# A change to a kernel

A Trainium2 kernel in Tile for eight cores. Each change is traced through the code before it is run; then its result is given, and at the end why.

## The inputs

From the reference program:

~~~python
D_MODEL = 1024
BATCH = 1
SEQ = 2048
DEPTH = 1
DEC_BATCH = 1
DEC_SEQ = 512
PAST_LEN = 128
HEAD_DIM = 64
A_HEADS = 8
A_WIDTH = A_HEADS * HEAD_DIM
B_HEADS = 4
B_QK_WIDTH = 2 * B_HEADS * HEAD_DIM
B_WIDTH = B_HEADS * 2 * HEAD_DIM
D_MIX = A_WIDTH + B_WIDTH
IN_SPLITS = (A_WIDTH, A_WIDTH, A_WIDTH, A_WIDTH, B_QK_WIDTH, B_QK_WIDTH, B_WIDTH, B_WIDTH)
D_IN_PROJ = A_WIDTH * 4 + B_QK_WIDTH * 2 + B_WIDTH * 2
DILATED_PATTERNS = ((128, 1), (512, 4), (2048, 16))
BAND_BLOCK = 64
DENSE_Q_BLOCK = 128
ROPE_THETA = 500000.0
ROPE_DIM = HEAD_DIM // 4
NORM_EPS = 1e-6
MASK_VALUE = -1e30
kernel_name = "hybrid_dilated_diff_encoder"
_drawn_inputs = setup_float32
def setup_float32(seed: int = 0) -> dict:
    key = jax.random.key(0)
    ks = jax.random.split(key, 16)
    f32 = jnp.float32
    return {
        "x_prompt": jax.random.normal(ks[0], (BATCH, SEQ, D_MODEL), f32),
        "x_sample": jax.random.normal(ks[1], (DEC_BATCH, DEC_SEQ, D_MODEL), f32),
        "c_prompt": jax.random.normal(ks[2], (BATCH, D_MODEL), f32),
        "c_sample": jax.random.normal(ks[3], (DEC_BATCH, D_MODEL), f32),
        "w_in": jax.random.normal(ks[4], (DEPTH, D_MODEL, D_IN_PROJ), f32) * D_MODEL ** -0.5,
        "w_out": jax.random.normal(ks[5], (DEPTH, D_MIX, D_MODEL), f32) * D_MIX ** -0.5,
        "g_pre": 1.0 + 0.02 * jax.random.normal(ks[6], (DEPTH, D_MODEL), f32),
        "g_post": 1.0 + 0.02 * jax.random.normal(ks[7], (DEPTH, D_MODEL), f32),
        "w_ada": jax.random.normal(ks[8], (DEPTH, D_MODEL, 3 * D_MODEL), f32) * (0.5 * D_MODEL ** -0.5),
        "b_ada": 0.01 * jax.random.normal(ks[9], (DEPTH, 3 * D_MODEL), f32),
        "lam_q1": 0.1 * jax.random.normal(ks[10], (DEPTH, HEAD_DIM), f32),
        "lam_k1": 0.1 * jax.random.normal(ks[11], (DEPTH, HEAD_DIM), f32),
        "lam_q2": 0.1 * jax.random.normal(ks[12], (DEPTH, HEAD_DIM), f32),
        "lam_k2": 0.1 * jax.random.normal(ks[13], (DEPTH, HEAD_DIM), f32),
        "g_sub": 1.0 + 0.02 * jax.random.normal(ks[14], (DEPTH, 2 * HEAD_DIM), f32),
    }
def setup_float32(seed=0):
    import zlib
    import numpy as np
    out = dict(_drawn_inputs(seed))
    spreads = {}
    factors = {'g_pre': 6.734,
     'g_post': 8.0,
     'b_ada': 3.918,
     'lam_q1': 8.0,
     'lam_q2': 3.569,
     'g_sub': 8.0}
    for name, (base, spread) in spreads.items():
        noise = np.random.default_rng([zlib.crc32(name.encode()), seed]).standard_normal(out[name].shape)
        drawn = base * np.exp(spread * noise) if base else spread * noise
        out[name] = __import__('jax').numpy.asarray(drawn.astype(out[name].dtype))
    for name, factor in factors.items():
        out[name] = (out[name] * factor).astype(out[name].dtype)
    return out
def setup_inputs():
    return {k: jnp.asarray(v).astype(jnp.bfloat16) for k, v in setup_float32(0).items()}
~~~

## The kernel

This version passes the check below. Parts that the changes do not touch are left out, as marked.

~~~python
import math
import numpy as np
import concourse.bass as bass
import concourse.tile as tile
from concourse import mybir
F32 = mybir.dt.float32
BF = mybir.dt.bfloat16
HF = mybir.dt.float16
ALU = mybir.AluOpType
ACT = mybir.ActivationFunctionType
AX = mybir.AxisListType
GROUP = [list(range(8))]
D = 1024
NT = 20
PO = 256
SO = 256 + 2048 + 256 + 64
PADDED = SO + 512 + 64
EPS = 1e-6
NEG = -1e30
SCALE = 0.125
def input_shard_spec():
    return {
        "w_ada": (None, None, ("core_a", "core_b", "hbm")),
        "b_ada": (None, ("core_a", "core_b", "hbm")),
    }
def _rope_tables():
    half = 8
    inv = 500000.0 ** (-np.arange(half, dtype=np.float32) / np.float32(half))
    inv = inv.astype(np.float32)
    out = np.zeros((128, NT, 32), np.float32)
    i = np.arange(128)
    for t in range(NT):
        if t < 16:
            pos = 1024 * (t // 8) + 512 * (i // 64) + 64 * (t % 8) + i % 64
        else:
            pos = 128 * (t - 16) + i
        ang = pos.astype(np.float32)[:, None] * inv[None, :]
        c, s = np.cos(ang), np.sin(ang)
        out[:, t, 0:8] = c
        out[:, t, 8:16] = c
        out[:, t, 16:24] = -s
        out[:, t, 24:32] = s
    return out
def _masks():
    import ml_dtypes
    n = np.arange(128)[:, None]
    c = np.arange(256)[None, :]
    m = np.zeros((128, 1152), np.float32)
    m[:, 0:256] = np.where((c >= n) & (c <= n + 128), 0.0, NEG)
    c = c[:, :128]
    band = np.abs(c - n) <= 64
    same = (c - n) % 4 == 0
    m[:, 256:384] = np.where(band, 0.0, NEG)
    m[:, 384:512] = np.where(band | same, 0.0, NEG)
    m[:, 512:640] = band.astype(np.float32) + same.astype(np.float32)
    for j in (640, 896):
        m[:, j:j + 128] = np.where(n >= c, 0.0, NEG)
        m[:, j + 128:j + 256] = np.where(n <= c, 0.0, NEG)
    return m.astype(ml_dtypes.bfloat16)
def kernel(tc, ins, outs):
    nc = tc.nc
    V, S, G, T, Y = nc.vector, nc.scalar, nc.gpsimd, nc.tensor, nc.sync
    lam_init = 0.8 - 0.6 * math.exp(0.0)
    import contextlib
    with contextlib.ExitStack() as st:
        P1 = st.enter_context(tc.tile_pool(name="const", bufs=1))
        W2 = st.enter_context(tc.tile_pool(name="work", bufs=2))
        PB = st.enter_context(tc.tile_pool(name="psb", bufs=2, space=bass.MemoryType.PSUM))
        PX = st.enter_context(tc.tile_pool(name="psx", bufs=2, space=bass.MemoryType.PSUM))
        PS = st.enter_context(tc.tile_pool(name="pss", bufs=2, space=bass.MemoryType.PSUM))
        early = contextlib.ExitStack()
        PE_ = early.enter_context(tc.tile_pool(name="early", bufs=1))
        WE = early.enter_context(tc.tile_pool(name="earlywork", bufs=2))
        DR = st.enter_context(tc.tile_pool(name="dr", bufs=1, space=bass.MemoryType.DRAM))
        st.enter_context(nc.allow_non_contiguous_dma(reason="small strided loads"))
        pid = nc.partition_id()
        xp, xs = ins["x_prompt"], ins["x_sample"]
        crow = PE_.tile([16, 128], BF, name="crow")
        S.dma_start(crow[0:8, :], ins["c_prompt"][0].rearrange("(k p) -> k p", p=128))
        S.dma_start(crow[8:16, :], ins["c_sample"][0].rearrange("(k p) -> k p", p=128))
        wada = PE_.tile([128, 8, 384], BF, name="wada")
        Y.dma_start(wada[:], ins["w_ada"][0].rearrange("(k p) c -> p k c", p=128))
        xo = PE_.tile([128, 3, D], BF, name="xo")
        rows = (128, 128, 64)
        def xrow(c):
            return xp[0, bass.ds(pid * 64 + 512 * c, 64), :] if c < 4 else xs[0, bass.ds(pid * 64, 64), :]
        Y.dma_start(xo[0:64, 1, :], xrow(2))
        Y.dma_start(xo[64:128, 1, :], xrow(3))
        Y.dma_start(xo[0:64, 2, :], xrow(4))
        Y.dma_start(xo[0:64, 0, :], xrow(0))
        Y.dma_start(xo[64:128, 0, :], xrow(1))
        bada = P1.tile([2, 384], BF, name="bada")
        Y.dma_start(bada[:], ins["b_ada"][0:1, :].to_broadcast([2, 384]))
        gpre = PE_.tile([8, 128], BF, name="gpre")
        Y.dma_start(gpre[:], ins["g_pre"][0].rearrange("(k p) -> k p", p=128))
        w_r = ins["w_in"][0].rearrange("(k p) c -> p k c", p=128)
        wq = PE_.tile([128, 8, 256], BF, name="wq")
        for j, seg in enumerate((0, 512, 2048, 2560)):
            Y.dma_start(wq[:, :, 64 * j:64 * j + 64], w_r[:, :, bass.ds(pid * 64 + seg, 64)])
        idf = P1.tile([128, 128], F32, name="idf")
        G.memset(idf[:], 0.0)
        G.affine_select(out=idf[:], in_=idf[:], compare_op=ALU.not_equal, fill=1.0, base=0,
                        pattern=[[-1, 128]], channel_multiplier=1)
        idh = P1.tile([128, 128], HF, name="idh")
        V.tensor_copy(idh[:], idf[:])
        idb = P1.tile([128, 128], BF, name="idb")
        V.tensor_copy(idb[:], idf[:])
        mhalf = P1.tile([128, 4], F32, name="mhalf")
        G.memset(mhalf[:], -0.5)
        modall = PE_.tile([2, 8, 384], F32, name="modall")
        halla = PE_.tile([128, 8, 8, 128], HF, name="halla")
        hallb = PE_.tile([128, 8, 8, 192], HF, name="hallb")
        vrecv = P1.tile([128, 8, 3, 194], BF, name="vrecv")
        recv0 = P1.tile([128, 8, 192], BF, name="recv0")
        recv1 = P1.tile([128, 8, 192], BF, name="recv1")
        recv2 = P1.tile([64, 8, 192], BF, name="recv2")
        og = [DR.tile([1024, D], BF, name="og%d" % j) for j in range(2)]
        hb_f = hallb[:].rearrange("p s k t -> p s (k t)")
        ha_f = halla[:].rearrange("p s k t -> p s (k t)")
        vr_f = vrecv[:].rearrange("p r t f -> p r (t f)")
        block = contextlib.ExitStack()
        cc = block.enter_context(tc.collective(
            replica_groups=GROUP, sems=11,
            shared_outs=[modall[:], hb_f, ha_f, vr_f, recv0[:], recv1[:], recv2[:], og[0][:, :], og[1][:, :]]))
        sems = list(cc.sems)
        def send(out_t, in_t, **pattern):
            rs = sems.pop(0)
            inc = cc.remote_dma_broadcast_einops(out_t, in_t, remote_sem=rs, **pattern)
            return lambda: cc.wait_inc(rs, inc, acquire=[out_t])
        high = contextlib.ExitStack()
        high.enter_context(tc.high_priority())
        cth = P1.tile([16, 128], F32, name="cth")
        S.activation(cth[:], crow[:], ACT.Tanh, scale=0.5)
        csil = P1.tile([16, 128], HF, name="csil")
        V.scalar_tensor_tensor(csil[:], cth[:], 1.0, crow[:], op0=ALU.add, op1=ALU.mult)
        ps = PS.tile([128, 16], HF, name="ps", tag="sm")
        T.transpose(ps[:], csil[:], idh[0:16, 0:16])
        cT = P1.tile([128, 16], HF, name="cT")
        V.tensor_copy(cT[:], ps[:])
        psm = PS.tile([2, 384], F32, name="psm", tag="sm")
        for k in range(8):
            T.matmul(psm[:], cT[:, k::8], wada[:, k, :], start=(k == 0), stop=(k == 7))
        mod = P1.tile([2, 384], F32, name="mod")
        V.scalar_tensor_tensor(mod[:], psm[:], 0.5, bada[:], op0=ALU.mult, op1=ALU.add)
        send(modall[:], mod[:], repeat="R p f -> S p R f")()
        high.close()
        wv = P1.tile([128, 8, D], BF, name="wv", tag="wgv")
        for n, c in enumerate((1024, 3072)):
            V.tensor_copy(wv[0:1, 0, 512 * n:512 * n + 1], mod[0:1, 0:1])
            Y.dma_start(wv[:, :, 512 * n:512 * n + 512], w_r[:, :, c:c + 512])
        rt_d = nc.inline_tensor(_rope_tables(), name="rope_tables")
        rt = PE_.tile([128, NT, 32], F32, name="rt")
        V.tensor_copy(rt[0:1, 0, 0:1], mod[0:1, 0:1])
        Y.dma_start(rt[:], rt_d[:, :, :])
        mk_d = nc.inline_tensor(_masks(), name="dil_masks")
        mk = P1.tile([128, 1152], BF, name="mk")
        Y.dma_start(mk[:], mk_d[:, :])
        mW, mF, mH, cH = mk[:, 0:256], mk[:, 256:384], mk[:, 384:512], mk[:, 512:640]
        mK = mk[:, 640:1152]
        high.enter_context(tc.high_priority())
        xn = PE_.tile([128, 3, D], HF, name="xn")
        for j in (1, 2, 0):
            r = rows[j]
            junk = W2.tile([128, D], BF, name="junk", tag="junk")
            ss = W2.tile([128, 1], F32, name="ss")
            S.activation(junk[0:r, :], xo[0:r, j, :], ACT.Square, accum_out=ss[0:r, :])
            V.tensor_scalar(ss[0:r, :], ss[0:r, :], 1.0 / D, EPS, op0=ALU.mult, op1=ALU.add)
            G.tensor_tensor(ss[0:r, :], ss[0:r, :], mhalf[0:r, 0:1], op=ALU.pow)
            V.tensor_scalar(xn[0:r, j, :], xo[0:r, j, :], ss[0:r, :], None, op0=ALU.mult)
        modf = modall[:].rearrange("s r f -> s (r f)")
        psg = PS.tile([128, 8], BF, name="psg", tag="sm")
        T.transpose(psg[:], gpre[:], idb[0:8, 0:8])
        gpT = P1.tile([128, 8], F32, name="gpT")
        V.tensor_copy(gpT[:], psg[:])
        psa = PS.tile([128, 16, 2], F32, name="psa", tag="sm")
        for k in range(16):
            T.transpose(psa[:, k, :], modf[:, 128 * k:128 * k + 128], idf[0:2, 0:2])
        sh = P1.tile([128, 8, 2], F32, name="sh")
        V.tensor_copy(sh[:], psa[:, 0:8, :])
        sc = P1.tile([128, 8, 2], F32, name="sc")
        V.scalar_tensor_tensor(sc[:], psa[:, 8:16, :], 1.0, gpT[:].unsqueeze(2).to_broadcast([128, 8, 2]),
                               op0=ALU.add, op1=ALU.mult)
        hTa = P1.tile([128, 8, 128], HF, name="hTa")
        hTb = P1.tile([128, 8, 192], HF, name="hTb")
        dst = {0: (hTa, 0, 0), 1: (hTb, 0, 0), 2: (hTb, 128, 1)}
        def own_h(j):
            r = rows[j]
            ht, off, sq = dst[j]
            pt = PS.tile([128, 8, 128], HF, name="pt", tag="sm")
            for k in range(8):
                T.transpose(pt[:, k, 0:r], xn[0:r, j, 128 * k:128 * k + 128], idh[0:r, 0:r])
            for k in range(8):
                if k % 2:
                    S.activation(ht[:, k, off:off + r], pt[:, k, 0:r], ACT.Identity,
                                 bias=sh[:, k, sq:sq + 1], scale=sc[:, k, sq:sq + 1])
                else:
                    V.tensor_scalar(ht[:, k, off:off + r], pt[:, k, 0:r], sc[:, k, sq:sq + 1],
                                    sh[:, k, sq:sq + 1], op0=ALU.mult, op1=ALU.add)
# ... lines 199 to 205 left out
        high.close()
        vsend = PE_.tile([128, 8, 3, 194], BF, name="vsend")
# ... lines 208 to 210 left out
        for j in (1, 2, 0):
            r = rows[j]
            ht, off, sq = dst[j]
            pv = PB.tile([128, 2, 512], F32, name="pv", tag="big")
# ... lines 215 to 223 left out
        lowQA = P1.tile([128, 2560], HF, name="lowQA")
        lowKA = P1.tile([128, PADDED], HF, name="lowKA")
        upQA = P1.tile([128, 2560], HF, name="upQA")
        upKA = P1.tile([128, PADDED], HF, name="upKA")
        lowQB = P1.tile([128, 2560], HF, name="lowQB")
        lowKB = P1.tile([128, 2560], HF, name="lowKB")
        upQB = P1.tile([128, 2560], HF, name="upQB")
        upKB = P1.tile([128, 2560], HF, name="upKB")
        for tl in (lowQA, lowKA, lowQB, lowKB):
# ... lines 233 to 239 left out
        def project(g):
            t0 = 4 * g
            qk = WE.tile([128, 4, 256], HF, name="qk")
            pp = PB.tile([128, 4, 256], F32, name="pp", tag="big")
            for u in range(4):
                for k in range(8):
                    kw = dict(start=(k == 0), stop=(k == 7))
                    if g < 4:
                        h = halla if g < 2 else hallb
                        T.matmul(pp[:, u, :], h[:, (t0 + u) % 8, k, 0:128], wq[:, k, :], **kw)
                    else:
                        for hh in range(2):
                            T.matmul(pp[64 * hh:64 * hh + 64, u, :], hallb[:, 2 * u + hh, k, 128:192], wq[:, k, :], **kw)
                if u % 2:
                    S.copy(qk[:, u - 1:u + 1, :], pp[:, u - 1:u + 1, :])
            x = qk[:].rearrange("p t (h e) -> p t h e", h=4)
            t1 = WE.tile([128, 4, 4, 16], F32, name="t1")
            t2 = WE.tile([128, 4, 4, 16], F32, name="t2")
            cs = rt[:, t0:t0 + 4, :].unsqueeze(2)
            G.tensor_tensor(t1[:], x[:, :, :, 0:16], cs[:, :, :, 0:16].to_broadcast([128, 4, 4, 16]), op=ALU.mult)
            G.tensor_tensor(t2[:, :, :, 0:8], x[:, :, :, 8:16], cs[:, :, :, 16:24].to_broadcast([128, 4, 4, 8]), op=ALU.mult)
            G.tensor_tensor(t2[:, :, :, 8:16], x[:, :, :, 0:8], cs[:, :, :, 24:32].to_broadcast([128, 4, 4, 8]), op=ALU.mult)
            G.tensor_tensor(x[:, :, :, 0:16], t1[:], t2[:], op=ALU.add)
            def tokview(tl, off, rows_):
                if g == 4:
                    return tl[rows_, off + (0 if off else 2048):][:, 0:512]
                w = tl[rows_, off:off + 2048].rearrange("p (c r i) -> p c r i", c=4, r=8)
                return w[:, 2 * (g // 2):2 * (g // 2) + 2, 4 * (g % 2):4 * (g % 2) + 4, :]
            lo, up = slice(0, 64), slice(64, 128)
            ka = PO if g < 4 else SO
            for a, (lq, uq, lk, uk) in enumerate(((lowQA, upQA, lowKA, upKA), (lowQB, upQB, lowKB, upKB))):
                tp = PS.tile([128, 4, 128], HF, name="tp", tag="sm")
                for u in range(4):
                    T.transpose(tp[:, u, :], qk[:, u, 128 * a:128 * a + 128], idh[:])
                def src(rows_, plain):
                    if g == 4 or plain:
                        return tp[rows_].rearrange("p a b -> p (a b)")
                    return tp[rows_].rearrange("p r (h i) -> p h r i", h=2)
                q_lo, q_up = tokview(lq, 0, lo), tokview(uq, 0, up)
                if a == 0:
                    k_lo, k_up, plain = tokview(lk, ka, lo), tokview(uk, ka, up), False
                else:
                    k_lo, k_up, plain = lk[lo, 512 * g:512 * g + 512], uk[up, 512 * g:512 * g + 512], True
                V.tensor_copy(q_lo, src(lo, False))
                S.copy(k_up, src(up, plain))
                if g < 4:
                    for hh in range(2):
                        Y.dma_start(q_up[:, hh], q_lo[:, hh])
                else:
                    Y.dma_start(q_up, q_lo)
                if g < 4 and not plain:
                    for hh in range(2):
                        Y.dma_start(k_lo[:, hh], k_up[:, hh])
                else:
                    Y.dma_start(k_lo, k_up)
        vB = lambda seq, kk: vBs[:, kk, :] if seq else vrecv[:, kk % 8, kk // 8, 65:194]
        project(4)
        zer = P1.tile([128, 5, 65], BF, name="zer")
        G.memset(zer[:], 0.0)
        vd = DR.tile([PADDED, 65], BF, name="vd")
# ... lines 300 to 303 left out
        vsd = DR.tile([512, 129], BF, name="vsd")
        vBs = P1.tile([128, 4, 129], BF, name="vBs")
        def values():
            for t in range(2):
                for h in range(2):
                    c = PO + 1024 * t + 512 * h
                    Y.dma_start(vd[c:c + 512, :].rearrange("(r i) d -> i r d", i=64),
                                vrecv[64 * h:64 * h + 64, :, t, 0:65])
            Y.dma_start(vd[SO:SO + 512, :].rearrange("(r i) d -> i r d", i=64), vrecv[0:64, :, 2, 0:65])
            Y.dma_start(vsd[:, :].rearrange("(r i) d -> i r d", i=64), vrecv[0:64, :, 2, 65:194])
            Y.dma_start(vBs[:], vsd[:, :].rearrange("(c p) d -> p c d", p=128))
        for g in (2, 3, 0, 1):
            project(g)
        wg = P1.tile([128, 8, D], BF, name="wg", tag="wgv")
        V.tensor_copy(wg[0:1, 0, 0:1], hTa[0:1, 0, 0:1])
        V.tensor_copy(wg[0:1, 0, 512:513], hTa[0:1, 0, 0:1])
        Y.dma_start(wg[:, :, 0:512], w_r[:, :, 1536:2048])
        Y.dma_start(wg[:, :, 512:1024], w_r[:, :, 3584:4096])
        lamv = P1.tile([128, 4, 64], BF, name="lamv")
        for j, n in enumerate(("lam_q1", "lam_k1", "lam_q2", "lam_k2")):
            Y.dma_start(lamv[:, j, :], ins[n][0:1, :].to_broadcast([128, 64]))
        gsT = P1.tile([128, 1], BF, name="gsT")
        Y.dma_start(gsT[:], ins["g_sub"][0].unsqueeze(1))
        gpost = P1.tile([128, D], BF, name="gpost")
        Y.dma_start(gpost[:], ins["g_post"][0:1, :].to_broadcast([128, D]))
        gd = DR.tile([2, D], F32, name="gd")
        Y.dma_start(gd[:, :], modf[:, 2048:3072])
        early.close()
        PL = st.enter_context(tc.tile_pool(name="late", bufs=1, reuse_waits="tile"))
        WF = st.enter_context(tc.tile_pool(name="fin", bufs=1, reuse_waits="tile"))
        WE3 = st.enter_context(tc.tile_pool(name="pework", bufs=6, reuse_waits="tile"))
        WL = st.enter_context(tc.tile_pool(name="latework", bufs=2, reuse_waits="tile"))
        vd1 = PL.tile([128, 17, 65], BF, name="vd1")
        vd4 = PL.tile([128, 5, 4, 65], BF, name="vd4")
        vd16 = PL.tile([128, 16, 65], BF, name="vd16")
        vs1 = PL.tile([128, 5, 65], BF, name="vs1")
        vs4 = PL.tile([128, 4, 65], BF, name="vs4")
        gg = PL.tile([128, 2, D], F32, name="gg")
        def late_loads():
            Y.dma_start(vd1[:], vd[PO - 64:PO - 64 + 17 * 128, :].rearrange("(c p) d -> p c d", p=128))
            Y.dma_start(vd4[:].rearrange("p c r d -> p c (r d)"),
                        vd[0:2560, :].rearrange("(c i r) d -> i c (r d)", c=5, r=4))
            Y.dma_start(vd16[:].rearrange("p r d -> p (r d)"), vd[PO:PO + 2048, :].rearrange("(j r) d -> j (r d)", r=16))
            Y.dma_start(vs1[:], vd[SO - 64:SO - 64 + 5 * 128, :].rearrange("(c p) d -> p c d", p=128))
            Y.dma_start(vs4[:].rearrange("p r d -> p (r d)"), vd[SO:SO + 512, :].rearrange("(j r) d -> j (r d)", r=4))
            for i, (r, sq) in enumerate(((slice(0, 128), 0), (slice(0, 64), 0), (slice(64, 128), 1))):
                n = r.stop - r.start
                s = min(i, 1)
                Y.dma_start(gg[r, s, :], gd[sq:sq + 1, :].to_broadcast([n, D]))
            for s in range(2):
                G.tensor_tensor(gg[:, s, :], gg[:, s, :], gpost[:], op=ALU.mult)
        def cols(base, start, n, step):
            a = base + start
            return slice(a, a + (n - 1) * step + 1, step)
        def qtiles(seq):
            groups = []
            if seq == 0:
# ... lines 361 to 370 left out
        QO = (0, 2048)
        KO = (PO, SO)
        def qsel(tl, seq, kind, d):
            b = d.get("b", 0)
            return tl[:, cols(QO[seq], d["r"] + 128 * b * d["dil"], 128, d["dil"])]
        def ksel(tl, seq, kind, d, start, n):
            return tl[:, cols(KO[seq], d["r"] + start * d["dil"], n, d["dil"])]
        def dil_max(seq):
            nb = 16 if seq == 0 else 4
            np_ = 3 - seq
            m = P1.tile([128, np_ * nb], F32, name="mA%d" % seq)
            for kind, grp in qtiles(seq):
                w = 256 if kind == "W" else 128
                pm = PB.tile([128, 2, 512], F32, name="pm", tag="big")
# ... lines 385 to 399 left out
                for i, d in enumerate(grp):
# ... lines 401 to 407 left out
                    jk = W2.tile([128, 256], BF, name="jk")
# ... lines 409 to 411 left out
            pr = PS.tile([np_ * nb, 128], F32, name="pr", tag="sm")
            T.transpose(pr[:], m[:], idf[:])
            mr = P1.tile([np_ * nb, 128], F32, name="mr%d" % seq)
            V.tensor_copy(mr[:], pr[:])
            md = DR.tile([np_ * nb, 128], F32, name="md%d" % seq)
            Y.dma_start(md[:, :], mr[:])
            mt = P1.tile([nb, 3, 128], F32, name="mt%d" % seq)
# ... lines 419 to 424 left out
            m2 = P1.tile([nb, 128], F32, name="m2%d" % seq)
# ... lines 426 to 432 left out
            mh = P1.tile([nb, 128], HF, name="mh%d" % seq)
            V.tensor_scalar(mh[:], m2[:], -1.0, None, op0=ALU.mult)
            mrow = DR.tile([nb, 128], HF, name="mrow%d" % seq)
            Y.dma_start(mrow[:, :], mh[:])
            Y.dma_start(lowQA[64:65, QO[seq]:QO[seq] + 128 * nb], mrow[:, :].rearrange("a b -> (a b)").unsqueeze(0))
        sends = [PL.tile([64, 8, 192], BF, name="send%d" % c) for c in range(5)]
        recvs = [recv0[0:64], recv0[64:128], recv1[0:64], recv2[:], recv1[64:128]]
        def scores(blocks, mask):
            pm = PX.tile([128, 512], F32, name="px", tag="ex")
            pe = WE3.tile([128, 512], BF, name="pe")
            T.matmul(pm[:], idb[:], mask, start=True, stop=False, skip_group_check=True)
            for k, q, o, n in blocks:
                T.matmul(pm[:, o:o + n], k, q, start=False, stop=True, skip_group_check=True)
            S.activation(pe[:], pm[:], ACT.Exp, scale=SCALE)
            return pe
        def dil_chunk(a):
            seq = 1 if a == 4 else 0
            q0 = 512 * a
            jobs = []
            for dil in (1, 4):
                if seq and dil == 4:
                    break
                for i in range(4):
                    if i % 2 == 0:
                        bl, jb = [], []
                    b, r = (4 * a + i, 0) if dil == 1 else (a, i)
                    if seq:
                        b, r = i, 0
                    qs = lowQA[:, cols(q0, 128 * i if dil == 1 else i, 128, dil)]
                    for u in range(2):
                        o = 256 * (i % 2) + 128 * u
                        s0 = 128 * b - 64 + 128 * u
                        bl.append((lowKA[:, cols(KO[seq], r + s0 * dil, 128, dil)], qs, o, 128))
                        vt = vs1[:, b + u, :] if seq else (vd1[:, b + u, :] if dil == 1 else vd4[:, b + u, r, :])
                        oc = slice(128 * i, 128 * i + 128) if dil == 1 else slice(i, 512, 4)
                        jb.append((vt, o, 128, oc))
                    if i % 2:
                        pe = scores(bl, mK)
                        jobs += [(pe,) + j for j in jb]
            bl, jb = [], []
            if seq == 0:
                for r in range(16):
                    bl.append((lowKA[:, cols(KO[0], r, 128, 16)], lowQA[:, cols(q0, r, 32, 16)], 32 * r, 32))
                    jb.append((vd16[:, r, :], 32 * r, 32, slice(r, 512, 16)))
                pe = scores(bl, mF[:, 32 * a:32 * a + 32].unsqueeze(1).to_broadcast([128, 16, 32]))
            else:
                for r in range(4):
                    bl.append((lowKA[:, cols(KO[1], r, 128, 4)], lowQA[:, cols(q0, r, 128, 4)], 128 * r, 128))
                    jb.append((vs4[:, r, :], 128 * r, 128, slice(r, 512, 4)))
                pe = scores(bl, mH.unsqueeze(1).to_broadcast([128, 4, 128]))
                pv = pe[:, 0:512].rearrange("p (a n) -> p a n", n=128)
                V.tensor_tensor(pv, pv, cH.unsqueeze(1).to_broadcast([128, 4, 128]), op=ALU.mult)
            jobs += [(pe,) + j for j in jb]
            po = PS.tile([65, 512], F32, name="po", tag="sm")
            for i, (p, vt, o, n, oc) in enumerate(jobs):
                T.matmul(po[:, oc], vt, p[:, o:o + n], start=(i == 0), stop=(i == len(jobs) - 1), skip_group_check=True)
            ob = WL.tile([65, 512], F32, name="ob")
            S.copy(ob[:], po[:])
            pt = PS.tile([128, 4, 65], F32, name="pot", tag="sm")
            for u in range(4):
                T.transpose(pt[:, u, :], ob[:, 128 * u:128 * u + 128], idf[0:65, 0:65])
            rc = W2.tile([128, 4, 1], F32, name="rc4")
            V.reciprocal(rc[:], pt[:, :, 64:65])
            for h in range(2):
                r = slice(64 * h, 64 * h + 64)
                V.tensor_tensor(sends[a][:, h::2, 0:64], pt[r, :, 0:64], rc[r].to_broadcast([64, 4, 64]), op=ALU.mult)
        def dense_max(a):
            c0 = 512 * a
            ng = P1.tile([128, 4], F32, name="ng%d" % a)
            if a < 4:
                mx = W2.tile([128, 4, 2], F32, name="mx")
                for hh in (1, 0):
                    for u in range(4):
                        q = slice(c0 + 128 * u, c0 + 128 * u + 128)
                        pm = PB.tile([128, 2, 512], F32, name="pm", tag="big")
                        T.matmul(pm[:, 0, :], lowQB[0:64, q], lowKB[0:64, 1024 * hh:1024 * hh + 512], start=True, stop=True)
                        T.matmul(pm[:, 1, :], upQB[64:128, q], upKB[64:128, 1024 * hh + 512:1024 * hh + 1024], start=True, stop=True)
                        V.tensor_reduce(mx[:, u, hh:hh + 1], pm[:].rearrange("p a b -> p (a b)"), axis=AX.X, op=ALU.max)
                V.tensor_reduce(ng[:], mx[:], axis=AX.X, op=ALU.max, negate=True)
            else:
                for u in range(0, 4, 2):
                    q = slice(c0 + 128 * u, c0 + 128 * u + 128)
                    q2 = slice(c0 + 128 * u + 128, c0 + 128 * u + 256)
                    pm = PB.tile([128, 2, 512], F32, name="pm", tag="big")
                    T.matmul(pm[:, 0, :], lowQB[0:64, q], lowKB[0:64, 2048:2560], start=True, stop=True)
                    T.matmul(pm[:, 1, :], upQB[64:128, q2], upKB[64:128, 2048:2560], start=True, stop=True)
                    V.tensor_reduce(ng[:, u:u + 2], pm[:], axis=AX.X, op=ALU.max, negate=True)
            pr = PS.tile([1, 512], F32, name="prb", tag="sm")
            for u in range(4):
                T.transpose(pr[:, 128 * u:128 * u + 128], ng[:, u:u + 1], idf[:])
            S.copy(lowQB[64:65, c0:c0 + 512], pr[:])
        def dense_attend(a):
            seq = 1 if a == 4 else 0
            c0 = 512 * a
            k0, nk = (2048, 4) if seq else (0, 16)
            pt = WL.tile([128, 16, 512], BF, name="PT")
            for kk in range(nk):
                pm = PX.tile([128, 512], F32, name="px", tag="ex")
                T.matmul(pm[:], lowKB[:, k0 + 128 * kk:k0 + 128 * kk + 128],
                         lowQB[:, c0:c0 + 512], start=True, stop=True)
                S.activation(pt[:, kk, :], pm[:], ACT.Exp, scale=SCALE)
            for u in range(4):
                po = PS.tile([128, 129], F32, name="pob", tag="sm")
                for kk in range(nk):
                    T.matmul(po[:], pt[:, kk, 128 * u:128 * u + 128], vB(seq, kk), start=(kk == 0), stop=(kk == nk - 1))
                rc = W2.tile([128, 1], F32, name="rc")
                V.reciprocal(rc[:], po[:, 128:129])
                V.tensor_scalar(sends[a][:, 2 * u, 64:192], po[0:64, 0:128], rc[0:64, :], None, op0=ALU.mult)
                S.activation(sends[a][:, 2 * u + 1, 64:192], po[64:128, 0:128], ACT.Copy, scale=rc[64:128, :])
        def exchange(a):
            send(recvs[a], sends[a][:], rearrange="R P S F -> S P R F")()
        GT = P1.tile([128, 8, 320], BF, name="GT")
        gs8 = P1.tile([128, 1], F32, name="gs8")
        nlam = P1.tile([128, 1], F32, name="nlam")
        def gates(fts):
            for f in fts:
                pg = PS.tile([128, 320], F32, name="pg", tag="sm")
# ... lines 550 to 553 left out
                th = W2.tile([128, 320], F32, name="th")
# ... lines 555 to 560 left out
        def lam():
            V.tensor_scalar(gs8[:], gsT[:], 0.5 * (1.0 - lam_init), None, op0=ALU.mult)
            lt = P1.tile([128, 2, 64], F32, name="lt")
            V.tensor_tensor(lt[:], lamv[:, 0::2, :], lamv[:, 1::2, :], op=ALU.mult)
            l2 = P1.tile([128, 2], F32, name="l2")
            V.tensor_reduce(l2[:], lt[:], axis=AX.X, op=ALU.add)
            S.activation(l2[:], l2[:], ACT.Exp)
            V.tensor_tensor(nlam[:], l2[:, 1:2], l2[:, 0:1], op=ALU.subtract)
            V.tensor_scalar(nlam[:], nlam[:], -lam_init, None, op0=ALU.add)
        xr = PL.tile([128, 3, D], BF, name="xr")
        def residual_loads():
            for j, p, c in ((0, 0, 0), (0, 64, 1), (1, 0, 2), (1, 64, 4), (2, 0, 3)):
                Y.dma_start(xr[p:p + 64, j, :], xrow(c))
        GCOL = ((0, 64), (128, 256), (192,))
        def finish(j):
            r = 64 if j == 2 else 128
            rv = (recv0, recv1, recv2)[j]
            y = WF.tile([128, D], BF, name="y")
            G.tensor_copy(y[0:r, 0:512].rearrange("p (h e) -> p h e", h=8), rv[0:r, :, 0:64])
            dd = WF.tile([128, 4, 128], F32, name="dd")
            V.scalar_tensor_tensor(dd[0:r], rv[0:r, 1::2, 64:192], nlam[0:r], rv[0:r, 0::2, 64:192],
                                   op0=ALU.mult, op1=ALU.add)
            d2 = WF.tile([128, 4, 128], F32, name="d2", tag="big32")
            V.tensor_tensor(d2[0:r], dd[0:r], dd[0:r], op=ALU.mult)
            sv = W2.tile([128, 4], F32, name="sv")
# ... lines 586 to 590 left out
            yT = WF.tile([128, 8, 128], BF, name="yT")
            pt = PS.tile([128, 8, 128], BF, name="pty", tag="sm")
# ... lines 593 to 596 left out
            pg = PB.tile([128, 2, 512], F32, name="pgo", tag="big")
# ... lines 598 to 602 left out
            junk = W2.tile([128, D], BF, name="junk", tag="junk")
            ss = W2.tile([128, 1], F32, name="ss")
# ... lines 605 to 607 left out
            tt = WF.tile([128, D], F32, name="tt", tag="big32")
            V.scalar_tensor_tensor(tt[0:r], pf, ss[0:r, :], gg[0:r, min(j, 1), :], op0=ALU.mult, op1=ALU.mult)
            ot = WF.tile([128, D], BF, name="ot")
            V.tensor_tensor(ot[0:r], tt[0:r], xr[0:r, j, :], op=ALU.add)
            o0 = outs[0][0]
            if j == 2:
                block.close()
                o2 = WL.tile([64, 8, D], BF, name="o2", tag="PT")
                with tc.collective(replica_groups=GROUP, shared_outs=[o2[:]], sems=1) as c2:
                    (rs,) = c2.sems
                    inc = c2.remote_dma_broadcast_einops(o2[:], ot[0:r], remote_sem=rs, repeat="R p f -> S p R f")
                    c2.wait_inc(rs, inc, acquire=[o2[:]])
                Y.dma_start(o0[1536:2048, :].rearrange("(r i) d -> i r d", r=8), o2[:])
                return
            send(og[j][:, :], ot[:], repeat="R p f -> S (R p) f")()
            v = og[j][:, :].rearrange("(r h i) d -> h r i d", r=8, h=2)
            d0, d1 = (0, 512) if j == 0 else (1024, None)
            for h, d in enumerate((d0, d1)):
                dst_ = outs[1][0] if d is None else o0[d:d + 512, :]
                Y.dma_start(dst_.rearrange("(r i) d -> r i d", r=8), v[h])
# ... lines 628 to 638 left out
        wo = P1.tile([128, 8, D], BF, name="wo", tag="wgv")
# ... lines 640 to 649 left out
        dense_max(3)
# ... lines 651 to 660 left out
~~~

## The check

Each version is built for the chip and then run in the instruction-level simulator with its race detector on. The run must end, and the outputs must be finite and agree with the reference within bounds. A version can fail by a data race, a semaphore race, a deadlock, NaN or inf, wrong values, a read of memory that it has not written, or a refusal by the build. The simulator fills memory that was never written with NaN and refuses most reads of bytes that still belong to an earlier tile. Tile gives a tile its slot at its first write; tiles of one tag take their slots in the order in which the code first writes them, while other ready work may be reordered; a deadlock over slots is found when the kernel is built. The race detector takes semaphore waits and drains, with what follows from them, as order. Queue order serves between TensorE's matmuls and transposes, except in the row-tile case below; on another engine it does not order a compute instruction's write after an earlier compute instruction's read, whatever the distance. It also counts as data races, when nothing orders them, two engines on one PSUM bank and 32-partition quadrant, reads included; two matmuls from different row tiles of one tiling mode into one bank and quadrant; and two Pool instructions in which different Q7 cores both read or both write the same 16 partitions, the cores being counted from each operand's start partition. A wait on an engine's compute instruction covers its earlier compute instructions. Most reads of SBUF or PSUM bytes last written under another tensor's name are refused, padding included.

## Change 1, to the kernel above

~~~diff
--- before.py
+++ after.py
@@ -75,60 +75,61 @@
         st.enter_context(nc.allow_non_contiguous_dma(reason="small strided loads"))
         pid = nc.partition_id()
         xp, xs = ins["x_prompt"], ins["x_sample"]
+        start = contextlib.ExitStack()
+        start.enter_context(tc.manual_schedule())
+        idf = P1.tile([128, 128], F32, name="idf")
+        G.memset(idf[:], 0.0)
+        G.affine_select(out=idf[:], in_=idf[:], compare_op=ALU.not_equal, fill=1.0, base=0,
+                        pattern=[[-1, 128]], channel_multiplier=1)
+        mhalf = P1.tile([128, 4], F32, name="mhalf")
+        G.memset(mhalf[:], -0.5)
         crow = PE_.tile([16, 128], BF, name="crow")
         S.dma_start(crow[0:8, :], ins["c_prompt"][0].rearrange("(k p) -> k p", p=128))
         S.dma_start(crow[8:16, :], ins["c_sample"][0].rearrange("(k p) -> k p", p=128))
-        wada = PE_.tile([128, 8, 384], BF, name="wada")
+        wada = PE_.tile([128, 8, 384], BF, name="wada", tag="wh")
         Y.dma_start(wada[:], ins["w_ada"][0].rearrange("(k p) c -> p k c", p=128))
-        xo = PE_.tile([128, 3, D], BF, name="xo")
+        xo = PE_.tile([128, 3, D], BF, name="xo", tag="xv")
         rows = (128, 128, 64)
         def xrow(c):
             return xp[0, bass.ds(pid * 64 + 512 * c, 64), :] if c < 4 else xs[0, bass.ds(pid * 64, 64), :]
         Y.dma_start(xo[0:64, 1, :], xrow(2))
         Y.dma_start(xo[64:128, 1, :], xrow(3))
         Y.dma_start(xo[0:64, 2, :], xrow(4))
-        Y.dma_start(xo[0:64, 0, :], xrow(0))
-        Y.dma_start(xo[64:128, 0, :], xrow(1))
         bada = P1.tile([2, 384], BF, name="bada")
         Y.dma_start(bada[:], ins["b_ada"][0:1, :].to_broadcast([2, 384]))
         gpre = PE_.tile([8, 128], BF, name="gpre")
         Y.dma_start(gpre[:], ins["g_pre"][0].rearrange("(k p) -> k p", p=128))
+        Y.dma_start(xo[0:64, 0, :], xrow(0))
+        Y.dma_start(xo[64:128, 0, :], xrow(1))
         w_r = ins["w_in"][0].rearrange("(k p) c -> p k c", p=128)
         wq = PE_.tile([128, 8, 256], BF, name="wq")
         for j, seg in enumerate((0, 512, 2048, 2560)):
             Y.dma_start(wq[:, :, 64 * j:64 * j + 64], w_r[:, :, bass.ds(pid * 64 + seg, 64)])
-        idf = P1.tile([128, 128], F32, name="idf")
-        G.memset(idf[:], 0.0)
-        G.affine_select(out=idf[:], in_=idf[:], compare_op=ALU.not_equal, fill=1.0, base=0,
-                        pattern=[[-1, 128]], channel_multiplier=1)
+        modall = PE_.tile([2, 8, 384], F32, name="modall")
+        halla = PE_.tile([128, 8, 8, 128], HF, name="halla")
+        hallb = PE_.tile([128, 8, 8, 192], HF, name="hallb")
+        vrecv = P1.tile([128, 8, 3, 194], BF, name="vrecv")
+        recv0 = P1.tile([128, 8, 192], HF, name="recv0")
+        recv1 = P1.tile([128, 8, 192], HF, name="recv1")
+        recv2 = P1.tile([64, 8, 192], HF, name="recv2")
+        hb_f = hallb[:].rearrange("p s k t -> p s (k t)")
+        ha_f = halla[:].rearrange("p s k t -> p s (k t)")
+        vr_f = vrecv[:].rearrange("p r t f -> p r (t f)")
+        block = contextlib.ExitStack()
+        cc, sems = None, []
+        def open_block(n, shared):
+            nonlocal cc
+            cc = block.enter_context(tc.collective(replica_groups=GROUP, sems=n, shared_outs=shared))
+            sems[:] = list(cc.sems)
+        open_block(7, [modall[:], hb_f, ha_f, vr_f, recv0[:], recv1[:]])
+        def send(out_t, in_t, **pattern):
+            rs, c = sems.pop(0), cc
+            inc = c.remote_dma_broadcast_einops(out_t, in_t, remote_sem=rs, **pattern)
+            return lambda: c.wait_inc(rs, inc, acquire=[out_t])
         idh = P1.tile([128, 128], HF, name="idh")
         V.tensor_copy(idh[:], idf[:])
         idb = P1.tile([128, 128], BF, name="idb")
         V.tensor_copy(idb[:], idf[:])
-        mhalf = P1.tile([128, 4], F32, name="mhalf")
-        G.memset(mhalf[:], -0.5)
-        modall = PE_.tile([2, 8, 384], F32, name="modall")
-        halla = PE_.tile([128, 8, 8, 128], HF, name="halla")
-        hallb = PE_.tile([128, 8, 8, 192], HF, name="hallb")
-        vrecv = P1.tile([128, 8, 3, 194], BF, name="vrecv")
-        recv0 = P1.tile([128, 8, 192], BF, name="recv0")
-        recv1 = P1.tile([128, 8, 192], BF, name="recv1")
-        recv2 = P1.tile([64, 8, 192], BF, name="recv2")
-        og = [DR.tile([1024, D], BF, name="og%d" % j) for j in range(2)]
-        hb_f = hallb[:].rearrange("p s k t -> p s (k t)")
-        ha_f = halla[:].rearrange("p s k t -> p s (k t)")
-        vr_f = vrecv[:].rearrange("p r t f -> p r (t f)")
-        block = contextlib.ExitStack()
-        cc = block.enter_context(tc.collective(
-            replica_groups=GROUP, sems=11,
-            shared_outs=[modall[:], hb_f, ha_f, vr_f, recv0[:], recv1[:], recv2[:], og[0][:, :], og[1][:, :]]))
-        sems = list(cc.sems)
-        def send(out_t, in_t, **pattern):
-            rs = sems.pop(0)
-            inc = cc.remote_dma_broadcast_einops(out_t, in_t, remote_sem=rs, **pattern)
-            return lambda: cc.wait_inc(rs, inc, acquire=[out_t])
-        high = contextlib.ExitStack()
-        high.enter_context(tc.high_priority())
         cth = P1.tile([16, 128], F32, name="cth")
         S.activation(cth[:], crow[:], ACT.Tanh, scale=0.5)
         csil = P1.tile([16, 128], HF, name="csil")
@@ -141,25 +142,9 @@
         for k in range(8):
             T.matmul(psm[:], cT[:, k::8], wada[:, k, :], start=(k == 0), stop=(k == 7))
         mod = P1.tile([2, 384], F32, name="mod")
-        V.scalar_tensor_tensor(mod[:], psm[:], 0.5, bada[:], op0=ALU.mult, op1=ALU.add)
-        send(modall[:], mod[:], repeat="R p f -> S p R f")()
-        high.close()
-        wv = P1.tile([128, 8, D], BF, name="wv", tag="wgv")
-        for n, c in enumerate((1024, 3072)):
-            V.tensor_copy(wv[0:1, 0, 512 * n:512 * n + 1], mod[0:1, 0:1])
-            Y.dma_start(wv[:, :, 512 * n:512 * n + 512], w_r[:, :, c:c + 512])
-        rt_d = nc.inline_tensor(_rope_tables(), name="rope_tables")
-        rt = PE_.tile([128, NT, 32], F32, name="rt")
-        V.tensor_copy(rt[0:1, 0, 0:1], mod[0:1, 0:1])
-        Y.dma_start(rt[:], rt_d[:, :, :])
-        mk_d = nc.inline_tensor(_masks(), name="dil_masks")
-        mk = P1.tile([128, 1152], BF, name="mk")
-        Y.dma_start(mk[:], mk_d[:, :])
-        mW, mF, mH, cH = mk[:, 0:256], mk[:, 256:384], mk[:, 384:512], mk[:, 512:640]
-        mK = mk[:, 640:1152]
-        high.enter_context(tc.high_priority())
         xn = PE_.tile([128, 3, D], HF, name="xn")
-        for j in (1, 2, 0):
+        pts = {}
+        def own_norm(j):
             r = rows[j]
             junk = W2.tile([128, D], BF, name="junk", tag="junk")
             ss = W2.tile([128, 1], F32, name="ss")
@@ -167,34 +152,52 @@
             V.tensor_scalar(ss[0:r, :], ss[0:r, :], 1.0 / D, EPS, op0=ALU.mult, op1=ALU.add)
             G.tensor_tensor(ss[0:r, :], ss[0:r, :], mhalf[0:r, 0:1], op=ALU.pow)
             V.tensor_scalar(xn[0:r, j, :], xo[0:r, j, :], ss[0:r, :], None, op0=ALU.mult)
-        modf = modall[:].rearrange("s r f -> s (r f)")
+            pt = PX.tile([128, 8, 128], HF, name="pt", tag="ex") if j == 0 else PB.tile([128, 8, 128], HF, name="pt", tag="big")
+            pts[j] = pt
+            for k in range(8):
+                T.transpose(pt[:, k, 0:r], xn[0:r, j, 128 * k:128 * k + 128], idh[0:r, 0:r])
+        own_norm(1)
+        V.scalar_tensor_tensor(mod[:], psm[:], 0.5, bada[:], op0=ALU.mult, op1=ALU.add)
+        send(modall[:], mod[:], repeat="R p f -> S p R f")()
         psg = PS.tile([128, 8], BF, name="psg", tag="sm")
         T.transpose(psg[:], gpre[:], idb[0:8, 0:8])
+        own_norm(2)
+        own_norm(0)
         gpT = P1.tile([128, 8], F32, name="gpT")
         V.tensor_copy(gpT[:], psg[:])
+        wv = P1.tile([128, 8, D], BF, name="wv", tag="wgv")
+        V.tensor_copy(wv[0:1, 0, 0:1], mod[0:1, 0:1])
+        for n, c in enumerate((1024, 3072)):
+            Y.dma_start(wv[:, :, 512 * n:512 * n + 512], w_r[:, :, c:c + 512])
+        rt_d = nc.inline_tensor(_rope_tables(), name="rope_tables")
+        rt = PE_.tile([128, NT, 32], F32, name="rt")
+        Y.dma_start(rt[:], rt_d[:, :, :])
+        mk_d = nc.inline_tensor(_masks(), name="dil_masks")
+        mk = P1.tile([128, 1152], BF, name="mk")
+        Y.dma_start(mk[:], mk_d[:, :])
+        mW, mF, mH, cH = mk[:, 0:256], mk[:, 256:384], mk[:, 384:512], mk[:, 512:640]
+        mK = mk[:, 640:1152]
+        modf = modall[:].rearrange("s r f -> s (r f)")
         psa = PS.tile([128, 16, 2], F32, name="psa", tag="sm")
         for k in range(16):
             T.transpose(psa[:, k, :], modf[:, 128 * k:128 * k + 128], idf[0:2, 0:2])
-        sh = P1.tile([128, 8, 2], F32, name="sh")
-        V.tensor_copy(sh[:], psa[:, 0:8, :])
         sc = P1.tile([128, 8, 2], F32, name="sc")
         V.scalar_tensor_tensor(sc[:], psa[:, 8:16, :], 1.0, gpT[:].unsqueeze(2).to_broadcast([128, 8, 2]),
                                op0=ALU.add, op1=ALU.mult)
+        sh = P1.tile([128, 8, 2], F32, name="sh")
+        V.tensor_copy(sh[:], psa[:, 0:8, :])
         hTa = P1.tile([128, 8, 128], HF, name="hTa")
         hTb = P1.tile([128, 8, 192], HF, name="hTb")
         dst = {0: (hTa, 0, 0), 1: (hTb, 0, 0), 2: (hTb, 128, 1)}
         def own_h(j):
             r = rows[j]
             ht, off, sq = dst[j]
-            pt = PS.tile([128, 8, 128], HF, name="pt", tag="sm")
             for k in range(8):
-                T.transpose(pt[:, k, 0:r], xn[0:r, j, 128 * k:128 * k + 128], idh[0:r, 0:r])
-            for k in range(8):
-                if k % 2:
-                    S.activation(ht[:, k, off:off + r], pt[:, k, 0:r], ACT.Identity,
+                if k in (1, 4, 7):
+                    S.activation(ht[:, k, off:off + r], pts[j][:, k, 0:r], ACT.Identity,
                                  bias=sh[:, k, sq:sq + 1], scale=sc[:, k, sq:sq + 1])
                 else:
-                    V.tensor_scalar(ht[:, k, off:off + r], pt[:, k, 0:r], sc[:, k, sq:sq + 1],
+                    V.tensor_scalar(ht[:, k, off:off + r], pts[j][:, k, 0:r], sc[:, k, sq:sq + 1],
                                     sh[:, k, sq:sq + 1], op0=ALU.mult, op1=ALU.add)
         own_h(1)
         own_h(2)
@@ -203,8 +206,8 @@
         got_a = send(ha_f, hTa[:].rearrange("p k t -> p (k t)"), repeat="R p f -> S p R f")
         got_b()
         got_a()
-        high.close()
-        vsend = PE_.tile([128, 8, 3, 194], BF, name="vsend")
+        start.close()
+        vsend = PE_.tile([128, 8, 3, 194], BF, name="vsend", tag="xv")
         G.memset(vsend[64:128, :, 2, :], 0.0)
         G.memset(vsend[:, :, :, 64:65], 1.0)
         G.memset(vsend[:, :, :, 193:194], 1.0)
@@ -237,6 +240,7 @@
         V.memset(lowKA[64:65, PO:PO + 2048], 1.0)
         V.memset(lowKA[64:65, SO:SO + 512], 1.0)
         V.memset(lowKB[64:65, :], 1.0)
+        hS = PE_.tile([128, 8, 512], HF, name="hS", tag="wh")
         def project(g):
             t0 = 4 * g
             qk = WE.tile([128, 4, 256], HF, name="qk")
@@ -244,12 +248,8 @@
             for u in range(4):
                 for k in range(8):
                     kw = dict(start=(k == 0), stop=(k == 7))
-                    if g < 4:
-                        h = halla if g < 2 else hallb
-                        T.matmul(pp[:, u, :], h[:, (t0 + u) % 8, k, 0:128], wq[:, k, :], **kw)
-                    else:
-                        for hh in range(2):
-                            T.matmul(pp[64 * hh:64 * hh + 64, u, :], hallb[:, 2 * u + hh, k, 128:192], wq[:, k, :], **kw)
+                    h = hS[:, k, 128 * u:128 * u + 128] if g == 4 else (halla if g < 2 else hallb)[:, (t0 + u) % 8, k, 0:128]
+                    T.matmul(pp[:, u, :], h, wq[:, k, :], **kw)
                 if u % 2:
                     S.copy(qk[:, u - 1:u + 1, :], pp[:, u - 1:u + 1, :])
             x = qk[:].rearrange("p t (h e) -> p t h e", h=4)
@@ -293,6 +293,9 @@
                 else:
                     Y.dma_start(k_lo, k_up)
         vB = lambda seq, kk: vBs[:, kk, :] if seq else vrecv[:, kk % 8, kk // 8, 65:194]
+        for k in range(0, 8, 2):
+            V.tensor_copy(hS[:, k:k + 2, :].rearrange("p k (r t) -> p k r t", r=8),
+                          hallb[:, :, k:k + 2, 128:192].rearrange("p r k t -> p k r t"))
         project(4)
         zer = P1.tile([128, 5, 65], BF, name="zer")
         G.memset(zer[:], 0.0)
@@ -315,8 +318,8 @@
         for g in (2, 3, 0, 1):
             project(g)
         wg = P1.tile([128, 8, D], BF, name="wg", tag="wgv")
-        V.tensor_copy(wg[0:1, 0, 0:1], hTa[0:1, 0, 0:1])
-        V.tensor_copy(wg[0:1, 0, 512:513], hTa[0:1, 0, 0:1])
+        V.tensor_copy(wg[0:1, 0, 0:1], vsend[0:1, 0, 0, 0:1])
+        V.tensor_copy(wg[0:1, 0, 512:513], vsend[0:1, 0, 0, 0:1])
         Y.dma_start(wg[:, :, 0:512], w_r[:, :, 1536:2048])
         Y.dma_start(wg[:, :, 512:1024], w_r[:, :, 3584:4096])
         lamv = P1.tile([128, 4, 64], BF, name="lamv")
@@ -332,6 +335,7 @@
         PL = st.enter_context(tc.tile_pool(name="late", bufs=1, reuse_waits="tile"))
         WF = st.enter_context(tc.tile_pool(name="fin", bufs=1, reuse_waits="tile"))
         WE3 = st.enter_context(tc.tile_pool(name="pework", bufs=6, reuse_waits="tile"))
+        WO = st.enter_context(tc.tile_pool(name="owork", bufs=2, reuse_waits="tile"))
         WL = st.enter_context(tc.tile_pool(name="latework", bufs=2, reuse_waits="tile"))
         vd1 = PL.tile([128, 17, 65], BF, name="vd1")
         vd4 = PL.tile([128, 5, 4, 65], BF, name="vd4")
@@ -435,7 +439,8 @@
             mrow = DR.tile([nb, 128], HF, name="mrow%d" % seq)
             Y.dma_start(mrow[:, :], mh[:])
             Y.dma_start(lowQA[64:65, QO[seq]:QO[seq] + 128 * nb], mrow[:, :].rearrange("a b -> (a b)").unsqueeze(0))
-        sends = [PL.tile([64, 8, 192], BF, name="send%d" % c) for c in range(5)]
+        send4 = PL.tile([64, 8, 192], HF, name="send4")
+        sends = [tl[0:64, 0:1536].rearrange("p (r f) -> p r f", r=8) for tl in (upQA, upKA, upQB, upKB)] + [send4[:]]
         recvs = [recv0[0:64], recv0[64:128], recv1[0:64], recv2[:], recv1[64:128]]
         def scores(blocks, mask):
             pm = PX.tile([128, 512], F32, name="px", tag="ex")
@@ -486,7 +491,7 @@
             po = PS.tile([65, 512], F32, name="po", tag="sm")
             for i, (p, vt, o, n, oc) in enumerate(jobs):
                 T.matmul(po[:, oc], vt, p[:, o:o + n], start=(i == 0), stop=(i == len(jobs) - 1), skip_group_check=True)
-            ob = WL.tile([65, 512], F32, name="ob")
+            ob = PL.tile([65, 512], F32, name="ob")
             S.copy(ob[:], po[:])
             pt = PS.tile([128, 4, 65], F32, name="pot", tag="sm")
             for u in range(4):
@@ -525,22 +530,25 @@
             seq = 1 if a == 4 else 0
             c0 = 512 * a
             k0, nk = (2048, 4) if seq else (0, 16)
-            pt = WL.tile([128, 16, 512], BF, name="PT")
-            for kk in range(nk):
-                pm = PX.tile([128, 512], F32, name="px", tag="ex")
-                T.matmul(pm[:], lowKB[:, k0 + 128 * kk:k0 + 128 * kk + 128],
-                         lowQB[:, c0:c0 + 512], start=True, stop=True)
-                S.activation(pt[:, kk, :], pm[:], ACT.Exp, scale=SCALE)
-            for u in range(4):
-                po = PS.tile([128, 129], F32, name="pob", tag="sm")
-                for kk in range(nk):
-                    T.matmul(po[:], pt[:, kk, 128 * u:128 * u + 128], vB(seq, kk), start=(kk == 0), stop=(kk == nk - 1))
-                rc = W2.tile([128, 1], F32, name="rc")
-                V.reciprocal(rc[:], po[:, 128:129])
-                V.tensor_scalar(sends[a][:, 2 * u, 64:192], po[0:64, 0:128], rc[0:64, :], None, op0=ALU.mult)
-                S.activation(sends[a][:, 2 * u + 1, 64:192], po[64:128, 0:128], ACT.Copy, scale=rc[64:128, :])
+            for e in range(2):
+                pt = WL.tile([128, 16, 256], BF, name="PT")
+                for kk in range(0, nk, 2):
+                    pm = PX.tile([128, 2, 256], F32, name="px", tag="ex")
+                    for u in range(2):
+                        T.matmul(pm[:, u, :], lowKB[:, k0 + 128 * (kk + u):k0 + 128 * (kk + u) + 128],
+                                 lowQB[:, c0 + 256 * e:c0 + 256 * e + 256], start=True, stop=True)
+                    S.activation(pt[:, kk:kk + 2, :], pm[:], ACT.Exp, scale=SCALE)
+                for v in range(2):
+                    u = 2 * e + v
+                    po = PS.tile([128, 129], F32, name="pob", tag="sm")
+                    for kk in range(nk):
+                        T.matmul(po[:], pt[:, kk, 128 * v:128 * v + 128], vB(seq, kk), start=(kk == 0), stop=(kk == nk - 1))
+                    rc = W2.tile([128, 1], F32, name="rc")
+                    V.reciprocal(rc[:], po[:, 128:129])
+                    V.tensor_scalar(sends[a][:, 2 * u, 64:192], po[0:64, 0:128], rc[0:64, :], None, op0=ALU.mult)
+                    S.activation(sends[a][:, 2 * u + 1, 64:192], po[64:128, 0:128], ACT.Copy, scale=rc[64:128, :])
         def exchange(a):
-            send(recvs[a], sends[a][:], rearrange="R P S F -> S P R F")()
+            send(recvs[a], sends[a], rearrange="R P S F -> S P R F")()
         GT = P1.tile([128, 8, 320], BF, name="GT")
         gs8 = P1.tile([128, 1], F32, name="gs8")
         nlam = P1.tile([128, 1], F32, name="nlam")
@@ -612,19 +620,16 @@
             o0 = outs[0][0]
             if j == 2:
                 block.close()
-                o2 = WL.tile([64, 8, D], BF, name="o2", tag="PT")
-                with tc.collective(replica_groups=GROUP, shared_outs=[o2[:]], sems=1) as c2:
-                    (rs,) = c2.sems
-                    inc = c2.remote_dma_broadcast_einops(o2[:], ot[0:r], remote_sem=rs, repeat="R p f -> S p R f")
-                    c2.wait_inc(rs, inc, acquire=[o2[:]])
+                o2 = WO.tile([64, 8, D], BF, name="o2", tag="o")
+                open_block(1, [o2[:]])
+                send(o2[:], ot[0:r], repeat="R p f -> S p R f")()
                 Y.dma_start(o0[1536:2048, :].rearrange("(r i) d -> i r d", r=8), o2[:])
                 return
-            send(og[j][:, :], ot[:], repeat="R p f -> S (R p) f")()
-            v = og[j][:, :].rearrange("(r h i) d -> h r i d", r=8, h=2)
-            d0, d1 = (0, 512) if j == 0 else (1024, None)
-            for h, d in enumerate((d0, d1)):
+            o = ogs[j]
+            send(o[:], ot[:], repeat="R p f -> S p R f")()
+            for h, d in enumerate((0, 512) if j == 0 else (1024, None)):
                 dst_ = outs[1][0] if d is None else o0[d:d + 512, :]
-                Y.dma_start(dst_.rearrange("(r i) d -> r i d", r=8), v[h])
+                Y.dma_start(dst_.rearrange("(r i) d -> i r d", r=8), o[64 * h:64 * h + 64])
         values()
         late_loads()
         residual_loads()
@@ -647,6 +652,9 @@
         dense_attend(1)
         dil_chunk(1)
         exchange(1)
+        block.close()
+        ogs = [WO.tile([128, 8, D], BF, name="o%d" % j, tag="o") for j in range(2)]
+        open_block(4, [recv1[:], recv2[:], ogs[0][:], ogs[1][:]])
         dense_max(3)
         dense_attend(2)
         dil_chunk(2)
~~~

### Trace

1. The hunks, in order.
- Start: `manual_schedule` opens; idf and mhalf move up; wada takes tag "wh", xo tag "xv"; recv0–2 become HF; the DRAM og tiles go; `open_block(7, …)` replaces the 11-semaphore block.
- `own_norm(j)` takes over the transposes, into PB "big" (j=1,2) and PX "ex" (j=0); mod, psg, wv, rt and mk are reordered.
- `own_h` reads `pts[j]`, with ScalarE on k = 1, 4, 7.
- vsend takes "xv"; hS [128,8,512] takes "wh"; `project(4)` reads hS.
- The wg corner writes read vsend instead of hTa.
- Pool WO, two slots; sends[0..3] are rows 0:64 of upQA, upKA, upQB, upKB, and send4 stays a PL tile, now HF; ob moves to PL.
- `dense_attend` runs in two halves, PT [128,16,256], px [128,2,256].
- `finish` sends into SBUF tiles `ogs[j]` or o2; a second block of 4 semaphores opens after `exchange(1)`.

2. Does written order starve a PSUM slot? Tag "sm" has two: ps in 0, psm in 1, psg in 0 after `V.tensor_copy(cT[:], ps[:])`, psa in 1 after the mod operation, which is issued before psa. "big" holds pts[1] and pts[2], "ex" holds pts[0]; the next "big" user is pv, after all three `own_h` calls. A pt is 8·128·2 = 2048 bytes, one bank. Every release precedes its taker, so there is no cycle.

3. Engine chains in that order: for j=1, ScalarE Square, VectorE, GpSimd pow, VectorE, TensorE; then mod is computed and sent. Each core sends modall before it waits for it, and the hb and ha sends both precede `got_b()` and `got_a()`. No wait needs a later instruction of its own core. In `own_h`, ScalarE and VectorE read one bank; that is a collision by the Trainium skill's PSUM page unless ordered. Both read the same tile, and Tile orders a same-bank pair of engines within a tile.

4. Shared tags. vsend's first write, `G.memset(vsend[64:128, :, 2, :], 0.0)`, takes xo's slot; xo's last reader is the xn write in `own_norm(0)`. hS takes wada's slot; its last readers are the psm matmuls. Slots are 9312 and 8192 bytes. Both releases lie earlier in the code.

5. hS content. The copies run k = 0, 2, 4, 6; both views have shape [128,2,8,64]. hS column 64r+t holds hallb[:, r, k, 128+t]. For u=0 columns 0:128 are r=0,1; for u=2, r=4,5; for u=3, r=6,7. The old pair `2 * u + hh` gave the same rows. All 8·512 columns are written before `project(4)`.

6. wv and wg. The single corner `wv[0:1, 0, 0:1]` is overwritten by the first DMA, a tracked write after write; the second DMA fills columns 512:1024. vsend[0, 0, 0, 0] must have been filled for vsend to be sent whole; the exact writer is in left-out lines. wg reads it before `early.close()`.

7. Do the send views hit live data? `project` writes up tiles through `up = slice(64, 128)`, and `dense_max` reads `upQB[64:128, q]` and `upKB[64:128, …]`. The views use rows 0:64, columns 0:1536 = 8·192. Each is inside its tensor: widths are 2560 and 3200. dil_max's reads are partly left out; a conflicting access would carry the same tile name and be ordered. Chunk a's 0:64 features come from `dil_chunk(a)` and its 64:192 from `dense_attend(a)`, so all 192 are filled before `exchange(a)`. Views, send4 and recvs are all HF, so no cast enters the transfer. Nothing printed suggests values near the fp16 limit.

8. `dense_attend`. px is 2·256·4 = 2048 bytes, one bank. u=1's `start=True` clears the bits of u=0's half, but u=0 is complete and, by the Trainium skill's PSUM page, only bits are cleared. Chunk 0, e=0, kk=0: keys 0:128 and 128:256, queries 0:256. e=1, kk=14: keys 1792:2048, queries 256:512. v=1 gives u=3, PT columns 128:256, so queries 384:512. For a=4, nk=4 gives kk=0,2, and only PT rows 0..3 are read. The halves cover everything.

9. Space after `early.close()`, in bytes. Late pools before: PL 37756, WF 12288, WE3 6144, WL 36864; total 93052. After: PL 27516, WF 12288, WE3 6144, WO 32768, WL 16384; total 95100. The passing early pools needed 88160 + 8192 = 96352 over the same constants, and the constants have not grown. The late total stays about 1.2 KiB below that; printed padding adds about 0.1 KiB. Left-out WF tiles, if any, cannot be counted. The early set shrinks by 4096.

10. Semaphores. Block one has 7: modall, hb, ha, vrecv make 4, leaving three exchanges. Listing recv0 and recv1 but not recv2 agrees with chunks 0, 4 and 1; chunk 4's call is in left-out lines. Block two has 4: chunk 2 into recv1[0:64], chunk 3 into recv2, and ogs[0], ogs[1]. 7+4 equals the former 11. recv1 is listed twice, but chunk 4's rows 64:128 are waited for before the first close, and chunk 2 lands on rows 0:64. `send` captures `c = cc`, so each wait uses its own block.

11. Output mapping. `o[64h+i, r, :]` comes from core r's ot row 64h+i; the DMA writes d+64r+i from it, as the old "(r h i)" view did. j=1, h=1 goes to outs[1]. The destination view and `o[64 * h:64 * h + 64]` are both [64,8,1024].

12. o2 is third in tag "o", so it takes ogs[0]'s slot after the two output DMAs of finish(0). Those depend only on finish(0)'s own send, so there is no circular wait. `block.close()` precedes the new block, whose peers write only what it shares.

13. Is the last block closed? The old form used `with`; now `open_block(1, [o2[:]])` enters `block`, and no printed line closes it again. `block` is not registered in `st`, and the tail is left out. The needed order is still printed: `send(…)()` waits before the output DMA reads o2. Whether the builder demands an exit, or objects to `start.close()` while the block opened inside it stays open, the Trainium skill does not say.

14. Forecast: no race, unwritten read or wrong index follows from the printed lines. The riskiest new access is remote data landing in o2 over ogs[0]'s slot; it is closed by the slot release after finish(0)'s DMAs and by the close and reopen before the send. The doubt left is the unclosed last collective, which would show at the build. A pass is the likelier outcome.

Verdict before the run: it passes the check (chance of passing: 66 in 100).

### Result

The version passed the check.

## Why change 1 passed

A near version was refused by the build:

~~~text
ValueError: Not enough space for pool "earlywork" with 8 kb per partition, max_allocated=0 in MemoryType.SB. There was 2.1875 kb per partition left
Pool allocated at kernel.py:88
~~~

From that version to this one:

~~~diff
--- before.py
+++ after.py
@@ -87,7 +87,7 @@
         S.dma_start(crow[0:8, :], ins["c_prompt"][0].rearrange("(k p) -> k p", p=128))
         S.dma_start(crow[8:16, :], ins["c_sample"][0].rearrange("(k p) -> k p", p=128))
-        wada = PE_.tile([128, 8, 384], BF, name="wada")
+        wada = PE_.tile([128, 8, 384], BF, name="wada", tag="wh")
         Y.dma_start(wada[:], ins["w_ada"][0].rearrange("(k p) c -> p k c", p=128))
-        xo = PE_.tile([128, 3, D], BF, name="xo")
+        xo = PE_.tile([128, 3, D], BF, name="xo", tag="xv")
         rows = (128, 128, 64)
         def xrow(c):
@@ -208,5 +208,5 @@
         got_a()
         start.close()
-        vsend = PE_.tile([128, 8, 3, 194], BF, name="vsend")
+        vsend = PE_.tile([128, 8, 3, 194], BF, name="vsend", tag="xv")
         G.memset(vsend[64:128, :, 2, :], 0.0)
         G.memset(vsend[:, :, :, 64:65], 1.0)
@@ -241,5 +241,5 @@
         V.memset(lowKA[64:65, SO:SO + 512], 1.0)
         V.memset(lowKB[64:65, :], 1.0)
-        hS = PE_.tile([128, 8, 512], HF, name="hS")
+        hS = PE_.tile([128, 8, 512], HF, name="hS", tag="wh")
         def project(g):
             t0 = 4 * g
~~~

The change adds hS, 8·512·2 = 8192 bytes per partition, to the early pools. The code's declared shapes give 88160 bytes for the old tiles of `PE_`, so 96352 with hS, and 8192 for "earlywork" (qk 2048, t1 and t2 1024 each, two slots).

The near version gave the four tiles no tags. Its build refused "earlywork" with 8 kb needed and 2.1875 kb (2240 bytes) left: 5952 bytes short.

`tag="wh"` on wada and hS keeps 8192 instead of 6144 + 8192; `tag="xv"` on xo and vsend keeps 9312 instead of 6144 + 9312. Each saves 6144, and `PE_` falls to 84064. With both, 6336 bytes stay free after "earlywork". Either tag alone would leave 192 (not run).

The rule, from Tile's description, is that tiles of one tag share slots sized to the largest. The sharing is safe because the earlier tile is finished in code order: wada is last read by the psm matmuls, xo by the xn write of `own_norm(0)`, both before hS's copies and vsend's first memset.

On a chip. No chip run of this version is shown, and a pass in the simulator leaves that open.

The trace in hindsight. The forecast was right. Steps 4 and 9 decided it: the releases behind both shared tags, and an early set that "shrinks by 4096" (88160 to 84064). The message fixes 98592 bytes for the early pools, so the late 95100, plus 100 of printed padding, had 3392 to spare as far as the late tiles are printed.

Step 10, "are waited for before the first close", is false as a reading of the printed lines: `wait_inc` only declares a count, and later accesses of the acquired rows wait; no printed line holds the close. That reason for listing recv1 twice fails, not the count of 11.

Step 13's "`send(…)()` waits" fails in the same way: the second call executes nothing, and it is the output DMA's read of o2 that waits for the count. The pass shows that neither the last collective nor the nested `start.close()` stops this build; whether a left-out line closes that collective is not shown. Steps 6, 7, 10 and 12 lean on left-out lines: vsend's fill, dil_max, chunk 4's call and the order of `finish`.

To carry over. When a change adds a tile to a pool that is nearly full, add up, at each point where that pool is open, every pool open there in bytes, counting for each tag its `bufs` slots at the size of its largest tile. Then check, for each shared tag with one slot, that the earlier tile has its last access, read or write, before the later one's first write.
